# A change to a kernel

A Trainium2 kernel in raw Bass. Each change is traced through the code before it is run; then its result is given, and at the end why.

## The inputs

From the reference program:

~~~python
D_MODEL = 1024
BATCH = 1
SEQ = 1024
DEPTH = 1
DEC_BATCH = 8
DEC_SEQ = 16
PAST_LEN = 1024
CHUNK = 64
D_RNN = 1024
N_LRU_BLOCKS = 16
LRU_BLOCK = D_RNN // N_LRU_BLOCKS
CONV_W = 4
LRU_C = 8.0
SB_HEADS = 4
SB_HEAD_DIM = 128
SB_WIDTH = SB_HEADS * SB_HEAD_DIM
Q_BLOCK = 128
KEY_BLOCK = 128
ML_HEADS = 4
ML_QK_DIM = 64
ML_V_DIM = 128
ML_QK_WIDTH = ML_HEADS * ML_QK_DIM
ML_V_WIDTH = ML_HEADS * ML_V_DIM
N_BRANCH = 3
N_EXPERTS = 32
TOP_K = 4
D_FF = 512
SWIGLU_LIMIT = 7.0
SWIGLU_ALPHA = 1.702
MAX_GROUP_BLOCK = 1024
D_PLE = 256
DN_ALPHA = (2 * DEPTH) ** 0.25
DN_BETA = (8 * DEPTH) ** -0.25
LN_EPS = 1e-5
IN_WIDTHS = (D_RNN, D_RNN, SB_WIDTH, SB_WIDTH, SB_WIDTH, ML_QK_WIDTH, ML_QK_WIDTH,
             ML_V_WIDTH, ML_V_WIDTH, ML_HEADS, ML_HEADS, N_BRANCH * D_MODEL)
N_IN = sum(IN_WIDTHS)
F_GATE_OFF = sum(IN_WIDTHS[:10])
F32 = jnp.float32
kernel_name = 'hybrid_streaming_encoder_step'
~~~

The reference program's inputs, by name, type and shape:

~~~text
x_prompt: float32 [1, 1024, 1024]
x_sample: float32 [8, 16, 1024]
cache_sb_k: float32 [1, 8, 1024, 4, 128]
cache_sb_v: float32 [1, 8, 1024, 4, 128]
state_conv: float32 [1, 8, 3, 1024]
state_lru: float32 [1, 8, 1024]
state_mlstm_c: float32 [1, 8, 4, 64, 128]
state_mlstm_n: float32 [1, 8, 4, 64]
state_mlstm_m: float32 [1, 8, 4]
p_prompt: float32 [1, 1, 1024, 256]
p_sample: float32 [1, 8, 16, 256]
w_in: float32 [1, 1024, 8200]
b_in: float32 [1, 8200]
conv_w: float32 [1, 4, 1024]
conv_b: float32 [1, 1024]
lru_wr: float32 [1, 16, 64, 64]
lru_br: float32 [1, 1024]
lru_wi: float32 [1, 16, 64, 64]
lru_bi: float32 [1, 1024]
lru_lambda: float32 [1, 1024]
ml_norm_g: float32 [1, 512]
w_pa: float32 [1, 1024, 1024]
w_pb: float32 [1, 512, 1024]
w_pc: float32 [1, 512, 1024]
w_out: float32 [1, 1024, 1024]
ln1_g: float32 [1, 1024]
ln1_b: float32 [1, 1024]
router_w: float32 [1, 1024, 32]
router_b: float32 [1, 32]
exp_w1: float32 [1, 32, 1024, 1024]
exp_b1: float32 [1, 32, 1024]
exp_w2: float32 [1, 32, 512, 1024]
exp_b2: float32 [1, 32, 1024]
ple_w: float32 [1, 256, 1024]
ple_gate_w: float32 [1, 1024, 1024]
ple_gate_b: float32 [1, 1024]
ln2_g: float32 [1, 1024]
ln2_b: float32 [1, 1024]
~~~

## The kernel

This version passes the check below. Parts that the changes do not touch are left out, as marked.

~~~python
from contextlib import ExitStack, contextmanager
import numpy as np
import concourse.bass as bass
from concourse import mybir
F32 = mybir.dt.float32
I32 = mybir.dt.int32
U32 = mybir.dt.uint32
F32R = mybir.dt.float32r
ALU = mybir.AluOpType
ACT = mybir.ActivationFunctionType
AX_X = mybir.AxisListType.X
P = 128
D = 1024
DT = D // P
TP = 1024
NB, LS = 8, 16
TS = NB * LS
T = TP + TS
NT = T // P
# ... lines 20 to 28 left out
NE, TOPK, FF = 32, 4, 512
FT = FF // P
# ... lines 31 to 39 left out
SLOTS = 192
NSLOT = T * TOPK + NE * SLOTS
MAXBLK = NSLOT // SLOTS
# ... lines 43 to 48 left out
    def sem(name):
        owned.append(nc.alloc_semaphore(name))
        return owned[-1]
# ... lines 52 to 64 left out
        lo = ctx.enter_context(nc.sbuf_tensor("w_stream_low", [P, self.WR * 512], F32R, side="right"))
        self.raw, self.hi, self.lo = (t[:].rearrange("p (s n) -> p s n", n=512) for t in (raw, hi, lo))
        self.a_raw, self.a_hi, self.a_lo = (t[:, 0:3 * DT * P].rearrange("p (s k c) -> p s k c", s=3, k=DT)
                                            for t in (raw, hi, lo))
        sem = ctx.enter_context(stage_semaphores(nc))
# ... lines 70 to 118 left out
def stage_front(nc, g, x_hi, x_lo, stream):
    with ExitStack() as ctx:
        sem = ctx.enter_context(stage_semaphores(nc))
        x = ctx.enter_context(nc.sbuf_tensor("x_tokens", [P, NT, D], F32))
        rows = ctx.enter_context(nc.sbuf_tensor("vector_rows", [P, P], F32))
# ... lines 124 to 136 left out
        turned = sem("x_turned")
# ... lines 138 to 153 left out
        def part(t, n):
# ... lines 155 to 159 left out
        def _(sp):
            xp = g.x_prompt[0].rearrange("(i p) d -> i p d", p=P)
            for i in range(NT):
                sp.dma_start(x[:, i, :], xp[i] if i < NT - 1 else g.x_sample.rearrange("b t d -> (b t) d")
                             ).then_inc(x_in[i], 16)
                if i == 2:
                    for dst, src in loads:
                        sp.dma_start(dst, src).then_inc(rows_in, 16)
# ... lines 168 to 172 left out
        def _(pool):
            pool.memset(g.ident[:], 0.0).then_inc(filled, 1)
            pool.wait_ge(filled, 1)
            pool.affine_select(out=g.ident[:], in_=g.ident[:], compare_op=ALU.not_equal, fill=1.0,
                               base=0, pattern=[[-1, P]], channel_multiplier=1).then_inc(ident_ready, 1)
# ... lines 178 to 185 left out
            pool.affine_select(out=g.tri_neg[:], in_=g.tri_neg[:], compare_op=ALU.is_ge, fill=0.0,
                               base=0, pattern=[[-1, P]], channel_multiplier=1)
            pool.affine_select(out=g.tri_before[:], in_=g.tri_before[:], compare_op=ALU.is_ge, fill=0.0,
                               base=-1, pattern=[[1, P]], channel_multiplier=-1)
            pool.affine_select(out=g.strict[:], in_=g.strict[:], compare_op=ALU.is_ge, fill=0.0,
                               base=-1, pattern=[[1, P]], channel_multiplier=-1)
            pool.affine_select(out=g.strict_s[:], in_=g.strict_s[:], compare_op=ALU.is_ge, fill=0.0,
                               base=-1, pattern=[[1, P]], channel_multiplier=-1).then_inc(masks, 1)
            pool.affine_select(out=g.causal[:], in_=g.causal[:], compare_op=ALU.is_ge, fill=NEG,
                               base=0, pattern=[[1, P]], channel_multiplier=-1)
            pool.affine_select(out=g.causal_s[:], in_=g.causal_s[:], compare_op=ALU.is_ge, fill=NEG,
                               base=0, pattern=[[1, P]], channel_multiplier=-1).then_inc(masks, 1)
            pool.affine_select(out=g.sel[:], in_=g.sel[:], compare_op=ALU.not_equal, fill=1.0,
                               base=0, pattern=[[-1, H], [0, P]], channel_multiplier=1)
            pool.wait_ge(masks, 2)
            for tile, fill in ((g.strict_s, 0.0), (g.causal_s, NEG)):
                view = tile[:].rearrange("s (b t) -> s b t", t=LS)
                pool.affine_select(out=view, in_=view, compare_op=ALU.is_ge, fill=fill, base=0,
                                   pattern=[[-LS, NB], [0, LS]], channel_multiplier=1)
        @block.tensor
        def _(pe):
            pe.wait_ge(ident_ready, 1)
            for n, (i, q) in enumerate(units):
# ... lines 209 to 214 left out
                last.then_inc(turned, 1)
                if n == 9:
                    pe.wait_ge(rows_in, 16 * len(loads))
                    nc.tensor.transpose(g.bank[6][:, 0:P], rows[:], g.ident[:]).then_inc(row_turned, 1)
# ... lines 219 to 223 left out
        def _(act):
            for n in range(len(units)):
                act.wait_ge(turned, n + 1)
                nc.scalar.copy(part(x_hi, n), bank(n)).then_inc(high, 1)
# ... lines 228 to 260 left out
def stage_lru(nc, g, x_hi, x_lo, stream):
    order = [("x", 0)] + [piece for m in range(DT) for piece in (("x", m + 1), ("g", m)) if piece[1] < DT]
    at = {piece: n for n, piece in enumerate(order)}
    with ExitStack() as ctx:
        sem = ctx.enter_context(stage_semaphores(nc))
        def sb(name, shape, dt=F32):
            return ctx.enter_context(nc.sbuf_tensor(name, shape, dt))
# ... lines 268 to 406 left out
        def _(act):
# ... lines 408 to 420 left out
            def gate_tanh(m):
                for c, (lo, hi) in enumerate(CHUNKS3):
# ... lines 423 to 427 left out
                    for half in range(2):
                        rows, src = slice(64 * half, 64 * half + 64), slice(64 - 64 * half, 128 - 64 * half)
# ... lines 430 to 553 left out
def stage_ml_project(nc, g, x_hi, x_lo, turn, m, stream):
    NBK, R = 6, 3
# ... lines 556 to 558 left out
    with ExitStack() as ctx:
        sem = ctx.enter_context(stage_semaphores(nc))
        def sb(name, shape, dt=F32):
            return ctx.enter_context(nc.sbuf_tensor(name, shape, dt))
# ... lines 563 to 572 left out
        spare = k_tok[0:H].rearrange("h i d -> h (i d)")
# ... lines 574 to 601 left out
        turned = sem("g_turned")
# ... lines 603 to 683 left out
        def _(pe):
# ... lines 685 to 704 left out
            def turn_gates():
# ... lines 706 to 711 left out
                last.then_inc(turned, 1)
# ... lines 713 to 715 left out
                last.then_inc(turned, 1)
# ... lines 717 to 771 left out
        def _(dve):
# ... lines 773 to 825 left out
            dve.wait_ge(turned, 2)
# ... lines 827 to 847 left out
        def _(act):
            def gate_rows(q):
                act.wait_ge(gate_prod, q + 1)
                for c, (lo, hi) in enumerate(GATE_PARTS[q]):
                    for a, row in enumerate((ig, fg)):
                        part = 32 * a
# ... lines 854 to 905 left out
        sem = ctx.enter_context(stage_semaphores(nc))
        def sb(name, shape, dt=F32):
            return ctx.enter_context(nc.sbuf_tensor(name, shape, dt))
# ... lines 909 to 1039 left out
        sem = ctx.enter_context(stage_semaphores(nc))
# ... lines 1041 to 1043 left out
        p, half, par = self.units[u]
# ... lines 1045 to 1054 left out
def stage_sb_prompt(nc, g, qT, kT, v_tok, cache):
    units = [(h, qb) for h in range(H) for qb in (4, 3, 5, 2, 6, 1, 7, 0)]
    N, LAG, R, WR = len(units), 3, 4, 4
    groups = [(n, lo, min(lo + 4, qb + 1)) for n, (h, qb) in enumerate(units) for lo in range(0, qb + 1, 4)]
    group_of = [[i for i, (m, lo, hi) in enumerate(groups) if m == n] for n in range(N)]
    with ExitStack() as ctx:
        sem = ctx.enter_context(stage_semaphores(nc))
        def sb(name, shape):
            return ctx.enter_context(nc.sbuf_tensor(name, shape, F32))
# ... lines 1064 to 1145 left out
        def _(pool):
            for n, (h, qb) in enumerate(units):
                pool.wait_ge(sig_ready, n + 1)
                for tile, fill in ((stay, 1.0), (w, 0.0)):
                    part = tile[:, n % R, qb * P:(qb + 1) * P]
                    last = pool.affine_select(out=part, in_=part, compare_op=ALU.is_ge, fill=fill, base=-1,
                                              pattern=[[-1, P]], channel_multiplier=1)
                last.then_inc(masked, 1)
        @block.vector
        def _(dve):
            one = g.ones[:, 0:1]
            def scan(n):
                keys = (units[n][1] + 1) * P
                part = stay[:, n % R, 0:keys][:, ::-1]
# ... lines 1160 to 1174 left out
def stage_sb_sample(nc, g, qT, k_new, v_new, cache):
# ... lines 1176 to 1178 left out
    F, U, KR, VR = len(phases), len(units), cache.KR, cache.VR
    HW = HALF * P
    with ExitStack() as ctx:
        sem = ctx.enter_context(stage_semaphores(nc))
        def sb(name, shape):
            return ctx.enter_context(nc.sbuf_tensor(name, shape, F32))
# ... lines 1185 to 1233 left out
        def _(pool):
# ... lines 1235 to 1241 left out
            pool.affine_select(out=seg[:], in_=seg[:], compare_op=ALU.is_ge, fill=0.0, base=0,
                               pattern=[[-LS, NB]], channel_multiplier=1).then_inc(zeroed, 1)
            pool.wait_ge(zeroed, 3)
            pool.affine_select(out=seg[:], in_=seg[:], compare_op=ALU.is_ge, fill=0.0, base=LS - 1,
                               pattern=[[LS, NB]], channel_multiplier=-1).then_inc(seg_ready, 1)
            pool.memset(y_rows[:], 0.0).then_inc(zeroed, 1)
        @block.tensor
        def _(pe):
# ... lines 1250 to 1314 left out
            nc.tensor.transpose(g.bank[6][:, 0:P], g.strict_s[:], g.ident[:]).then_inc(mask_turned, 1)
# ... lines 1316 to 1386 left out
        def _(dve):
            one = g.ones[:, 0:1]
            def scan(f):
                p, half = phases[f]
                lo, hi = half * HW, (half + 1) * HW
                part = stay[:, p % 2, lo:hi][:, ::-1]
# ... lines 1393 to 1421 left out
            def new_left():
# ... lines 1423 to 1432 left out
                for p in range(G):
                    part = stay_new[:, p, ::-1]
# ... lines 1435 to 1462 left out
def stage_mlstm(nc, g, m, ycT, load_ahead):
    U, S_IN, E_M, G_W = range(4)
    A = HD + 1
    with ExitStack() as ctx:
        sem = ctx.enter_context(stage_semaphores(nc))
        def sb(name, shape):
            return ctx.enter_context(nc.sbuf_tensor(name, shape, F32))
# ... lines 1470 to 1558 left out
        def _(pool):
# ... lines 1560 to 1563 left out
            pool.affine_select(out=seg[:], in_=seg[:], compare_op=ALU.is_ge, fill=0.0, base=0,
                               pattern=[[-LS, NB]], channel_multiplier=1).then_inc(filled, 1)
            pool.wait_ge(filled, 3)
            pool.affine_select(out=seg[:], in_=seg[:], compare_op=ALU.is_ge, fill=0.0, base=LS - 1,
                               pattern=[[LS, NB]], channel_multiplier=-1).then_inc(filled, 1)
# ... lines 1569 to 1701 left out
        def _(dve):
# ... lines 1703 to 1767 left out
            for i in range(NT):
                for h in range(H):
                    part = hc[:, i, h * P:(h + 1) * P]
# ... lines 1771 to 1775 left out
        def sb(name, shape):
            return ctx.enter_context(nc.sbuf_tensor(name, shape, F32))
# ... lines 1778 to 1783 left out
        self.src = ((g.w_pa, DT, 0), (g.w_pb, H, 0), (g.w_pc, H, H))
# ... lines 1785 to 1793 left out
        for half in range(2):
# ... lines 1795 to 1811 left out
        half, k = divmod(n, DT)
        sp.dma_start(self.w[:, n % self.WR, :], self.source[:, k, half * 512:(half + 1) * 512]
                     ).then_inc(self.w_in[n % self.WR], 16)
def stage_mix(nc, g, mixT, yb, yc, early, out_early):
# ... lines 1816 to 1822 stand in the diff
            return ctx.enter_context(nc.sbuf_tensor(name, shape, dt))
        x_hi = sb("xT_chunk_high", [P, DT, CHUNK3], F32R)
# ... lines 1825 to 1832 left out
        sig = sb("gate_sigmoid", [P, RING, CHUNK3])
# ... lines 1834 to 1849 left out
        Y_PARTS = {0: (0, yb, 0), 1: (H, yc, 0), DT: (0, xa, 0), 2 * DT: (H, xa, H)}
# ... lines 1851 to 1870 left out
        def _(pe):
            for n, (c, r, m) in enumerate(units):
                if n >= NSET:
                    pe.wait_ge(mul_ready, n - NSET + 1)
# ... lines 1875 to 1895 left out
        def _(act):
# ... lines 1897 to 1903 left out
            def y_high_part(n):
                c = n // U
                to, src, first = Y_PARTS[n % U]
# ... lines 1907 to 1909 left out
                for k in range(H):
                    nc.scalar.copy(y_hi[:, to + k, :], src[:, first + k, cols]).then_inc(y_high, 1)
# ... lines 1912 to 1921 left out
            for n, (c, r, m) in enumerate(units):
# ... lines 1923 to 1930 left out
                if n >= RING:
                    act.wait_ge(mul_ready, n - RING + 1)
                    if adds(n - RING + 1):
                        act.wait_ge(add_ready, adds(n - RING + 1))
# ... lines 1935 to 1939 left out
        def _(dve):
# ... lines 1941 to 1945 left out
            def y_low_part(n):
                c = n // U
                to, src, first = Y_PARTS[n % U]
# ... lines 1949 to 1988 left out
def stage_out(nc, g, mixT, x1T, early, load_ahead):
    R, WR = 3, OutInputs.WR
    w, w_in = early.w, early.w_in
    pieces = [(half, k) for half in range(2) for k in range(DT)]
    with ExitStack() as ctx:
        sem = ctx.enter_context(stage_semaphores(nc))
        def sb(name, shape, dt=F32):
            return ctx.enter_context(nc.sbuf_tensor(name, shape, dt))
# ... lines 1997 to 2023 left out
        turned = sem("o_turned")
# ... lines 2025 to 2029 left out
        def _(sp):
# ... lines 2031 to 2034 left out
            for i in range(NT):
                if i >= R:
                    sp.wait_ge(x1_out[i % R], 16 * (i // R))
                    sp.wait_ge(turned, 2 * (i - R + 1))
                src = xp[i] if i < NT - 1 else g.x_sample.rearrange("b t d -> (b t) d")
                sp.dma_start(x[:, i % R, :], src).then_inc(x_in[i % R], 16)
                if i == 0:
                    for a, v in enumerate((g.ln1_g, g.ln1_b)):
                        sp.dma_start(norm[:, a, :], v.broadcast_to([P, D])).then_inc(norm_in, 16)
# ... lines 2044 to 2046 left out
        def _(pe):
            def turn(i):
# ... lines 2049 to 2052 left out
                for half in range(2):
# ... lines 2054 to 2059 left out
                    last.then_inc(turned, 1)
# ... lines 2061 to 2079 left out
        def _(dve):
# ... lines 2081 to 2094 left out
            for i in range(NT):
                s = i % R
                dve.wait_ge(x_in[s], 16 * (i // R + 1))
                for half in range(2):
                    n = 2 * i + half
                    part = x[:, s, half * 512:(half + 1) * 512]
# ... lines 2101 to 2122 left out
        def _(act):
            def move(i):
                for half in range(2):
                    n = 2 * i + half
                    act.wait_ge(turned, n + 1)
# ... lines 2128 to 2170 left out
        def sb(name, shape):
            return ctx.enter_context(nc.sbuf_tensor(name, shape, F32))
# ... lines 2173 to 2179 left out
        half, k = n // PIECES, n % PIECES
# ... lines 2181 to 2184 left out
        rows = self.g.p_prompt[0, 0, i * P:(i + 1) * P, :] if i < NT - 1 else self.g.p_sample[0].rearrange(
            "b t d -> (b t) d")
# ... lines 2187 to 2194 left out
def stage_route(nc, g, x1T, early):
    R = 3
    rw, rb, wr, p_tok, rw_in, w_in, p_in = (early.rw, early.rb, early.wr, early.p_tok, early.rw_in, early.w_in,
                                            early.p_in)
    with ExitStack() as ctx:
        sem = ctx.enter_context(stage_semaphores(nc))
        def sb(name, shape, dt=F32):
            return ctx.enter_context(nc.sbuf_tensor(name, shape, dt))
        cmp = sb("block_compare", [P, MAXBLK, NE])
# ... lines 2204 to 2218 left out
        before = sb("picked_before_tile", [P, NT + 1, NE])
        blocks = sb("blocks", [P, 4, NE])
        gsum = sb("gate_sum", [P, NT, 1])
        dest_f = sb("dest_f", [P, NT * TOPK])
        bid = sb("block_ids", [P, MAXBLK])
        ctl_f = sb("control_f", [P, 1 + MAXBLK])
        code = sb("pick_tokens_gates", [P, NT, TOPK, 2], I32)
        dest = sb("pick_slots", [P, NT * TOPK], I32)
        fill = sb("unused_slots", [P, NSLOT // 64, 2], I32)
# ... lines 2228 to 2231 left out
        bg = sb("ple_gate_bias", [P, D])
        pT_hi = sb("pT_high", [P, 2, T], F32R)
        pT_lo = sb("pT_low", [P, 2, T], F32R)
# ... lines 2235 to 2240 stand in the diff
        x_high = sem("t_x_high")
        x_split = sem("t_x_split")
# ... lines 2243 to 2269 left out
        scattered = sem("t_scattered")
# ... lines 2271 to 2281 left out
        def _(sp):
# ... lines 2283 to 2286 left out
                sp.dma_start(x1[:, n % R, :], g.x1_d[i * P:(i + 1) * P, half * 512:(half + 1) * 512]
                             ).then_inc(x1_in[n % R], 16)
# ... lines 2289 to 2294 stand in the diff
            sp.dma_start(g.table_d.rearrange("(p c) o -> p (c o)", p=64), fill[0:64].rearrange("p c o -> p (c o)")
                         ).then_inc(fill_out, 16)
# ... lines 2297 to 2299 left out
            for i in range(3, NT):
                sp.wait_ge(p_turned, (i - 3) // 2 + 1)
# ... lines 2302 to 2307 stand in the diff
            pool.wait_ge(b2_clear, 1)
            pool.memset(b2_p[:].bitcast(F32), 0.0).then_inc(b2_clear, 1)
# ... lines 2310 to 2312 left out
            pool.memset(fill[:, :, 1], 0).then_inc(ids_ready, 1)
            pool.iota(code[:, :, :, 0], pattern=[[P, NT], [0, TOPK]], base=0, channel_multiplier=1)
# ... lines 2315 to 2320 stand in the diff
            pool.wait_ge(gates_kept, 1)
            pool.wait_ge(w_split, 2 * PIECES)
            for i in range(NT):
                for k in range(TOPK):
                    c = i * TOPK + k
                    pool.indirect_dma_start(
                        out=g.table_d, out_offset=bass.IndirectOffsetOnAxis(ap=dest[:, c:c + 1], axis=0),
                        in_=code[:, i, k, :], in_offset=None).then_inc(scattered, 16)
            pool.wait_ge(scattered, 16 * NT * TOPK)
        @block.tensor
        def _(pe):
# ... lines 2332 to 2354 left out
            for i in range(NT):
# ... lines 2356 to 2358 left out
                for k in range(2):
                    last = nc.tensor.transpose(g.bank[6 + i // 2 % 2][:, (k * 2 + i % 2) * P:(k * 2 + i % 2 + 1) * P],
                                               p_tok[:, i % 3, k * P:(k + 1) * P], g.ident[:])
                if i % 2 or i == NT - 1:
                    last.then_inc(p_turned, 1)
                if i == 3:
                    pe.wait_ge(logit_moved, 3)
                    for j in range(NT):
# ... lines 2367 to 2372 stand in the diff
                    pe.wait_ge(mul_ready, n - 1)
                gate, proj = g.bank[2 + 2 * (n % 2)], g.bank[3 + 2 * (n % 2)]
                for k in range(PIECES):
# ... lines 2376 to 2379 left out
                    else:
                        if k == DT and half == 0:
                            pe.wait_ge(p_moved, i // 2 + 1)
                        hi, lo = (part[:, k - DT, i * P:(i + 1) * P] for part in (pT_hi, pT_lo))
# ... lines 2384 to 2388 left out
                        last.then_inc(w_free, 1)
# ... lines 2390 to 2395 stand in the diff
                                     start=True, stop=True).then_inc(rank_prod, 1)
                    turn_gates()
# ... lines 2398 to 2403 stand in the diff
                i, half = units[n]
# ... lines 2405 to 2443 left out
            for n, (i, half) in enumerate(units):
# ... lines 2445 to 2454 left out
                if n == 0:
                    for half in range(2):
# ... lines 2457 to 2459 left out
                        act.dma_start(g.residual_d[T + P:T + SLOTS, cols],
                                      pT_hi[0:SLOTS - P, half, 0:512].bitcast(F32)).then_inc(pad_out, 16)
# ... lines 2462 to 2465 left out
        def _(dve):
# ... lines 2467 to 2487 left out
            def add_residual(n):
# ... lines 2489 to 2498 left out
                part = x1[:, n % R, :]
# ... lines 2500 to 2541 left out
            nblk, upto, base, one = (blocks[:, a, :] for a in range(4))
            def count_blocks():
# ... lines 2544 to 2557 left out
                link(nc.vector.tensor_tensor(base, upto, nblk, ALU.subtract))
                link(nc.vector.tensor_scalar(base, base, float(SLOTS), None, ALU.mult))
            def place():
                link(nc.vector.tensor_tensor(rank[:], rank[:], base.unsqueeze(1).broadcast_to([P, NT, NE]), ALU.add))
                for k in range(TOPK):
# ... lines 2563 to 2566 left out
            def set_control():
                link(nc.vector.tensor_tensor(cmp[:], upto.unsqueeze(1).broadcast_to([P, MAXBLK, NE]),
                                             bid[:].unsqueeze(2).broadcast_to([P, MAXBLK, NE]), ALU.is_le))
                link(nc.vector.tensor_reduce(ctl_f[:, 1:], cmp[:], AX_X, ALU.add))
                link(nc.vector.tensor_scalar(ctl_f[:, 1:], ctl_f[:, 1:], float(NE - 1), None, ALU.min))
                link(nc.vector.tensor_scalar(bid[:, 0::2], bid[:, 0::2], upto[:, NE - 1:NE], None, ALU.is_lt))
# ... lines 2573 to 2578 stand in the diff
            rows_low(1)
            for c in range(5):
                n = min(2, NT - 2 * c)
                part = slice(2 * c * P, (2 * c + n) * P)
                dve.wait_ge(p_high, c + 1)
# ... lines 2584 to 2589 stand in the diff
                if n + 2 < len(units):
                    rows_low(n + 2)
# ... lines 2592 to 2596 left out
                    count_blocks()
                if n == 4:
# ... lines 2599 to 2604 stand in the diff
    HF = FF // 2
    GLU_LIMIT = float(np.float32(7.0 / (1.0 + np.exp(-1.702 * 7.0))))
    OUTS = ((6, 1, 0), (7, 1, 1), (4, 0, 0), (5, 0, 1))
    with ExitStack() as ctx:
        sem = ctx.enter_context(stage_semaphores(nc))
        def sb(name, shape, dt=F32):
            return ctx.enter_context(nc.sbuf_tensor(name, shape, dt))
        w1 = sb("expert_w1", [P, 2, DT, 2, HF])
        w2 = sb("expert_w2", [P, FT, D])
        w1_lo = sb("expert_w1_low", [P, 2, DT, 2, HF], F32R)
# ... lines 2615 to 2627 stand in the diff
        xgT = sb("slot_rowsT", [P, 2, DT, 2, SLOTS], F32R)
        hid = sb("gate_and_up", [P, 2, 2, SLOTS])
        low = sb("low_part_and_bias", [P, 2, 2, SLOTS])
        act_t = sb("expert_act", [P, 2, SLOTS])
        act_p = sb("expert_act_parts", [P, FT, 2 * SLOTS], F32R)
# ... lines 2633 to 2656 stand in the diff
        t_high = sem("e_t_high")
        t_moved = sem("e_t_moved")
# ... lines 2659 to 2687 left out
        def expert_of(eng, n):
            return eng.value_load(g.ctl[0:1, bass.ds(n + 1, 1)], min_val=0, max_val=NE - 1)
# ... lines 2690 to 2692 left out
        def _(sp):
            def load_w1(e, pair):
                src = g.exp_w1[0][bass.ds(e, 1)].rearrange("o (k p) n -> p (o k) n", p=P)
                for part in range(2):
                    lo = part * FF + pair * HF
                    sp.dma_start(w1[:, pair, :, part, :], src[:, :, lo:lo + HF]).then_inc(w1_in[pair], 16)
# ... lines 2699 to 2711 stand in the diff
            e = expert_of(sp, 1)
            sp.wait_ge(w1_split, 2)
            load_w1(e, 0)
            sp.wait_ge(w1_all_split, 1)
            load_w1(e, 1)
            def step(n, par, ahead):
# ... lines 2718 to 2721 left out
                if ahead == 2:
                    e2 = expert_of(sp, n + 2)
                    sp.wait_ge(w1_split, 3 * n + 5)
                    load_w1(e2, 0)
                    sp.wait_ge(w1_all_split, n + 2)
                    load_w1(e2, 1)
            each_block(sp, step)
        @block.gpsimd
        def _(pool):
            def wait(semaphore, value):
                pool.wait_ge(semaphore, value)
                pool.nop().then_inc(waits_passed, 1)
            def gather(n):
                pool.tensor_copy(idx[:], table[:, bass.ds(n, 1), 0:2].rearrange("p o r -> p (o r)")
                                 ).then_inc(idx_ready, 1)
                wait(idx_ready, n + 1)
                for r, (lo, rows) in enumerate(ROWS):
                    pool.indirect_dma_start(
                        out=xg[0:rows, r, :], out_offset=None, in_=g.x1_d,
                        in_offset=bass.IndirectOffsetOnAxis(ap=idx[0:rows, r:r + 1], axis=0)
                    ).then_inc(xg_in, 16)
            def keep_codes(n):
                pool.tensor_copy(out_idx[:], table[:, bass.ds(n, 1), 2:4].rearrange("p o r -> p (o r)")
                                 ).then_inc(codes_kept, 1)
                wait(codes_kept, n + 1)
            def w1_last_low_part(m):
                wait(w1_high, 4 * m + FT)
                pool.tensor_tensor(w1_chunk(w1_lo, FT - 1), w1_chunk(w1, FT - 1),
                                   w1_chunk(w1_hi, FT - 1).bitcast(F32), ALU.subtract).then_inc(w1_last_split, 1)
# ... lines 2751 to 2768 stand in the diff
            def step(n, par, ahead):
                if ahead:
                    wait(t_ready, 4 * n + 8)
                    if ahead == 2:
                        gather(n + 2)
                    w1_last_low_part(n + 1)
                keep_codes(n)
                wait(y_free, 4 * n + 8)
                for r, (lo, rows) in enumerate(ROWS):
                    pool.indirect_dma_start(
                        out=g.residual_d, out_offset=bass.IndirectOffsetOnAxis(ap=out_idx[0:rows, r:r + 1], axis=0),
                        in_=y[0:rows, r, :], in_offset=None, compute_op=ALU.add).then_inc(y_out, 16)
                wait(y_out, 32 * n + 32)
# ... lines 2782 to 2784 left out
        def _(pe):
            def turn_rows(m, q):
                pe.wait_ge(xg_in, 32 * m + 32)
                pe.wait_ge(t_moved, 4 * m + q + 1)
                for k in range(2):
                    for r, (lo, rows) in enumerate(ROWS):
                        f = 2 * q + k
                        last = nc.tensor.transpose(
                            g.bank[q % 2][:, (2 * k + r) * P:(2 * k + r + 1) * P],
                            xg[:, r, f * P:(f + 1) * P], g.ident[:])
# ... lines 2795 to 2812 stand in the diff
                n4 = 4 * n
                for f in range(FT):
                    if f < FT - 1:
# ... lines 2816 to 2821 left out
                    for part in range(2):
                        out = g.bank[2 + f % 2 * 2 + part]
                        for k in range(DT):
                            if f == 0 and part == 0 and k % 2 == 0:
                                pe.wait_ge(t_moved, n4 + k // 2 + 3)
                            hi, lo = (w1_chunk(tile, f)[:, k, part, :] for tile in (w1_hi, w1_lo))
                            nc.tensor.matmul(out[:, 0:2 * SLOTS], hi, xgT[:, par, k].rearrange("p a s -> p (a s)"),
# ... lines 2829 to 2834 left out
                for f in range(FT):
                    pe.wait_ge(w2_split, n4 + f + 1)
                    pe.wait_ge(act_split, n4 + f + 1)
                    for bank, r, half in OUTS:
                        lo, rows = ROWS[r]
# ... lines 2840 to 2842 left out
                        if r:
                            both = act_r1[:, f, :]
                            nc.tensor.matmul(out, both, w2_hi[:, f, cols], start=(f == 0), stop=False)
                            last = nc.tensor.matmul(out, both, w2_lo[:, f, cols], start=False, stop=(f == FT - 1))
                        else:
# ... lines 2848 to 2850 left out
                            last = nc.tensor.matmul(out, a_lo, w2_hi[:, f, cols], start=False, stop=(f == FT - 1))
                        if f == FT - 1:
                            last.then_inc(y_ready, 1)
            each_block(pe, step)
# ... lines 2855 to 2861 stand in the diff
                nc.scalar.copy(xgT[:, par, 2 * q:2 * q + 2, 0, :],
                               g.bank[q % 2][:].rearrange("p (k s) -> p k s", k=2)[:, :, 0:SLOTS]).then_inc(t_high, 1)
            for f in range(FT):
# ... lines 2865 to 2868 left out
            def step(n, par, ahead):
                n4 = 4 * n
                for f in range(FT):
                    act.wait_ge(h_ready, n4 + f + 1)
                    act.wait_ge(b1_picked, n + 1)
                    for part in range(2):
                        last = nc.scalar.activation(low[:, f % 2, part, :],
                                                    g.bank[2 + 2 * (f % 2) + part][:, SLOTS:2 * SLOTS],
                                                    ACT.Identity, bias=b1[:, par, part * FT + f:part * FT + f + 1])
# ... lines 2878 to 2892 left out
                for u, (bank, r, half) in enumerate(OUTS):
                    act.wait_ge(y_ready, n4 + u + 1)
                    cols = slice(half * 512, (half + 1) * 512)
                    if r:
                        nc.scalar.activation(y[0:S1, 1, cols], g.bank[bank][S1:2 * S1, :], ACT.Copy,
                                             scale=gate[S1:2 * S1, par, 1:2]).then_inc(y_low, 1)
# ... lines 2899 to 2901 left out
                if ahead:
                    w1_high_part(FT - 1, n + 1)
            each_block(act, step)
        @block.vector
        def _(dve):
            def w1_low_part(f, m4):
                dve.wait_ge(w1_high, m4 + f + 1)
                nc.vector.tensor_tensor(w1_chunk(w1_lo, f), w1_chunk(w1, f), w1_chunk(w1_hi, f).bitcast(F32),
                                        ALU.subtract).then_inc(w1_split, 1)
            def rows_low_part(par, m, q):
                dve.wait_ge(t_high, 4 * m + q + 1)
# ... lines 2913 to 2943 stand in the diff
                    for q in range(4):
                        rows_low_part(0, 0, q)
            def step(n, par, ahead):
                n4 = 4 * n
                e = expert_of(dve, n)
                nc.vector.tensor_copy(b1[:, par, :], b1T[:, bass.ds(e, 1), :].rearrange("p o f -> p (o f)")
                                      ).then_inc(b1_picked, 1)
                nc.vector.tensor_copy(gate[:, par, :], gate_table[:, bass.ds(n, 1), :].rearrange("p o r -> p (o r)")
# ... lines 2952 to 2954 left out
                for f in range(FT):
# ... lines 2956 to 2981 left out
                for u, (bank, r, half) in enumerate(OUTS[0:2]):
                    part = y[0:S1, r, half * 512:(half + 1) * 512]
                    dve.wait_ge(y_low, 2 * n + u + 1)
                    nc.vector.scalar_tensor_tensor(out=part, in0=g.bank[bank][0:S1, :], scalar=gate[0:S1, par, 1:2],
                                                   in1=part, op0=ALU.mult, op1=ALU.add).then_inc(y_free, 1)
# ... lines 2987 to 2989 left out
def stage_combine(nc, g):
    with ExitStack() as ctx:
        sem = ctx.enter_context(stage_semaphores(nc))
        def sb(name, shape):
            return ctx.enter_context(nc.sbuf_tensor(name, shape, F32))
# ... lines 2995 to 3012 left out
        def _(sp):
            for i in range(NT):
                sp.dma_start(res[:, i, :], g.residual_d[i * P:(i + 1) * P, :]).then_inc(res_in[i], 16)
                if i == 0:
                    for a, v in enumerate((g.ln2_g, g.ln2_b)):
                        sp.dma_start(norm[:, a, :], v.broadcast_to([P, D])).then_inc(norm_in, 16)
# ... lines 3019 to 3062 left out
def build_program(nc, i, o):
# ... lines 3064 to 3072 left out
    g.x1_d = nc.dram_tensor("x1_scratch", (T + 1, D), F32).ap()
    g.residual_d = nc.dram_tensor("residual_scratch", (T + SLOTS, D), F32).ap()
# ... lines 3075 to 3080 left out
    g.table_d = nc.dram_tensor("slot_table_scratch", (NSLOT, 2), I32).ap()
    with ExitStack() as ctx:
        def sb(name, shape, dt=F32):
            return ctx.enter_context(nc.sbuf_tensor(name, shape, dt))
        g.pair = bank_pairs(nc, ctx)
        g.bank = [g.pair[i // 2][:, i % 2, :] for i in range(8)]
# ... lines 3087 to 3092 stand in the diff
            g.ones, g.neg_ones, g.tri_neg, g.tri_before = (
# ... lines 3094 to 3168 left out
~~~

## The check

Each version is built for the chip and then run in the instruction-level simulator with its race detector on. The run must end, and the outputs must be finite and agree with the reference within bounds. A version can fail by a data race, a semaphore race, a deadlock, NaN or inf, wrong values, a read of memory that it has not written, or a refusal by the build. The simulator fills memory that was never written with NaN and refuses most reads of bytes that still belong to an earlier tile.

## Change 1, to the kernel above

~~~diff
--- before.py
+++ after.py
@@ -1816,7 +1816,7 @@
     ORDER = [(r, m) for r in (1, 2, 0) for m in range(DT)]
     C, U = len(CHUNKS3), len(ORDER)
     units = [(c, r, m) for c in range(C) for r, m in ORDER]
-    NSET, RING = 4, 4
+    NSET, RING = 4, 3
     with ExitStack() as ctx:
         sem = ctx.enter_context(stage_semaphores(nc))
         def sb(name, shape, dt=F32):
@@ -2235,6 +2235,22 @@
         x1 = sb("x1_rows", [P, R, 512])
         t = sb("ple_work", [P, 3, 512])
         lgT = t[0:NE].rearrange("p a n -> p (a n)")[:, 0:T]
+        b1_rows = cmp[:, NT * TOPK:NT * TOPK + 2 * P // NE, :].rearrange("p (a b) e -> p a (b e)", a=2)
+        place_of = sb("slot_place", [P, 2])
+        unused = sb("slot_unused", [P, MAXBLK])
+        spare = cmp[0:MAXBLK].rearrange("p b e -> p (b e)")
+        table_rows = spare[:, 0:2 * SLOTS]
+        table_f = spare[:, 2 * SLOTS:4 * SLOTS].rearrange("b (a s) -> b a s", a=2)
+        SLOT_ROWS = ((0, P), (P, SLOTS - P))
+        b1_in = sem("t_b1_in")
+        b1_turned = sem("t_b1_turned")
+        b1_moved = sem("t_b1_moved")
+        table_clear = sem("t_table_clear")
+        table_in = sem("t_table_in")
+        table_cast = sem("t_table_cast")
+        table_turned = sem("t_table_turned")
+        tokens_moved = sem("t_tokens_moved")
+        unused_ready = sem("t_unused_ready")
         w_high = sem("t_w_high")
         w_split = sem("t_w_split")
         w_free = sem("t_w_free")
@@ -2289,6 +2305,9 @@
             for a in range(3):
                 sp.dma_start(b2_raw[a * NE:(a + 1) * NE, :], g.exp_b2[0]).then_inc(b2_in, 16)
             sp.dma_start(bg[:], g.ple_gate_b.broadcast_to([P, D])).then_inc(bg_in, 16)
+            for half in range(2):
+                sp.dma_start(b1_rows[:, half, :], g.exp_b1[0].rearrange("e (f p) -> (e f) p", p=P)
+                             [half * P:(half + 1) * P, :]).then_inc(b1_in, 16)
             for n in range(R):
                 load_rows(n)
             sp.wait_ge(ids_ready, 1)
@@ -2302,6 +2321,9 @@
                 early.load_p(sp, i)
             for n in range(R, len(units)):
                 load_rows(n)
+            sp.wait_ge(scattered, 16 * NT * TOPK)
+            sp.dma_start(table_rows.bitcast(I32), g.table_d.rearrange("(b s) o -> b (s o)", s=SLOTS)
+                         ).then_inc(table_in, 16)
         @block.gpsimd
         def _(pool):
             pool.memset(gate_T[:].bitcast(F32), 0.0).then_inc(b2_clear, 1)
@@ -2315,6 +2337,12 @@
             pool.iota(eid[:], pattern=[[1, NE]], base=0, channel_multiplier=0, allow_small_or_imprecise_dtypes=True)
             pool.iota(bid[:], pattern=[[1, MAXBLK]], base=0, channel_multiplier=0,
                       allow_small_or_imprecise_dtypes=True).then_inc(ids_ready, 1)
+            pool.iota(place_of[:], pattern=[[P, 2]], base=0, channel_multiplier=1,
+                      allow_small_or_imprecise_dtypes=True).then_inc(table_clear, 1)
+            pool.wait_ge(table_clear, 1)
+            pool.memset(g.gate_table[:], 0.0).then_inc(table_clear, 1)
+            pool.wait_ge(table_clear, 2)
+            pool.memset(g.table[:], T).then_inc(table_clear, 1)
             pool.wait_ge(fill_out, 16)
             pool.wait_ge(ids_ready, 2)
             pool.wait_ge(dest_ready, 1)
@@ -2367,6 +2395,10 @@
                         last = nc.tensor.transpose(g.bank[0][:, j * NE:(j + 1) * NE], lgT[:, j * P:(j + 1) * P],
                                                    g.ident[0:NE, 0:NE])
                     last.then_inc(logit_prod, 1)
+                    pe.wait_ge(b1_in, 32)
+                    for j in range(2):
+                        last = nc.tensor.transpose(g.bank[1][:, j * P:(j + 1) * P], b1_rows[:, j, :], g.ident[:])
+                    last.then_inc(b1_turned, 1)
             for n, (i, half) in enumerate(units):
                 pe.wait_ge(x_split, n + 1)
                 if n >= 2:
@@ -2390,6 +2422,7 @@
                 last.then_inc(prod, 1)
                 if n == 1:
                     pe.wait_ge(picked_ready, 1)
+                    pe.wait_ge(b1_moved, 2)
                     nc.tensor.matmul(g.bank[0][:, 0:NT * NE], g.tri_before[:], picked[:].rearrange("p i e -> p (i e)"),
                                      start=True, stop=True).then_inc(rank_prod, 1)
                     nc.tensor.matmul(g.bank[1][:, 0:NT * NE], g.ones[:], picked[:].rearrange("p i e -> p (i e)"),
@@ -2398,6 +2431,11 @@
                     bias_rows(0)
                 if n:
                     bias_rows(n)
+            pe.wait_ge(table_cast, 1)
+            for a in range(2):
+                for r, (lo, rows) in enumerate(SLOT_ROWS):
+                    nc.tensor.transpose(g.bank[a][0:rows, r * 64:r * 64 + MAXBLK], table_f[:, a, lo:lo + rows],
+                                        g.ident[0:MAXBLK, 0:MAXBLK]).then_inc(table_turned, 1)
         @block.scalar
         def _(act):
             def rows_high(n):
@@ -2573,6 +2611,32 @@
                 link(nc.vector.tensor_reduce(ctl_f[:, 0:1], bid[:, 0::2], AX_X, ALU.add))
                 link(nc.vector.tensor_scalar(ctl_f[:, 0:1], ctl_f[:, 0:1], 1.0, None, ALU.subtract))
                 link(nc.vector.tensor_copy(g.ctl[:], ctl_f[:]))
+            def move_b1():
+                dve.wait_ge(b1_turned, 1)
+                turned = g.bank[1][:, 0:2 * P].rearrange("p (e f) -> p e f", e=NE)
+                nc.vector.tensor_copy(g.b1T[:, :, 0:FT], turned[:, :, 0:FT]).then_inc(b1_moved, 1)
+                nc.vector.tensor_scalar(g.b1T[:, :, FT:], turned[:, :, FT:], 1.0, None, ALU.add).then_inc(b1_moved, 1)
+            def cast_table():
+                dve.wait_ge(table_in, 16)
+                words = table_rows.rearrange("b (s a) -> b a s", a=2)
+                nc.vector.tensor_copy(table_f[:, 0, :], words[:, 0, :].bitcast(I32))
+                nc.vector.tensor_copy(table_f[:, 1, :], words[:, 1, :]).then_inc(table_cast, 1)
+            def keep_table():
+                dve.wait_ge(table_clear, 3)
+                for r, (lo, rows) in enumerate(SLOT_ROWS):
+                    tokens = g.bank[0][0:rows, r * 64:r * 64 + MAXBLK]
+                    dve.wait_ge(table_turned, r + 1)
+                    nc.vector.tensor_copy(g.table[0:rows, :, r], tokens).then_inc(tokens_moved, 1)
+                    nc.vector.tensor_scalar(unused[0:rows, :], tokens, T - 0.5, None, ALU.is_gt).then_inc(unused_ready, 1)
+                    dve.wait_ge(unused_ready, r + 1)
+                    dve.wait_ge(tokens_moved, r + 1)
+                    nc.vector.scalar_tensor_tensor(out=g.table[0:rows, :, 2 + r], in0=unused[0:rows, :],
+                                                   scalar=place_of[0:rows, r:r + 1], in1=tokens, op0=ALU.mult,
+                                                   op1=ALU.add)
+                dve.wait_ge(table_turned, 4)
+                nc.vector.tensor_copy(g.gate_table[:, :, 0], g.bank[1][:, 0:MAXBLK])
+                for lo in (0, SLOTS - P):
+                    nc.vector.tensor_copy(g.gate_table[lo:lo + SLOTS - P, :, 1], g.bank[1][0:SLOTS - P, 64:64 + MAXBLK])
             rows_low(0)
             for n in range(PIECES):
                 weight_low(n)
@@ -2584,6 +2648,7 @@
                 nc.vector.tensor_tensor(pT_lo[:, :, part],
                                         g.bank[6 + c % 2][:].rearrange("p (k t) -> p k t", k=2)[:, :, 0:n * P],
                                         pT_hi[:, :, part].bitcast(F32), ALU.subtract).then_inc(p_moved, 1)
+            move_b1()
             pick()
             for n in range(len(units)):
                 add_bias(n)
@@ -2599,6 +2664,9 @@
                     place()
                 if n == 5:
                     set_control()
+                if n == 2 * NT - 2:
+                    cast_table()
+            keep_table()
 def stage_experts(nc, g):
     S0, S1 = P, SLOTS - P
     ROWS = ((0, S0), (S0, S1))
@@ -2615,13 +2683,9 @@
         w2_lo = sb("expert_w2_low", [P, FT, D], F32R)
         w1_hi = sb("expert_w1_high", [P, 2, DT, 2, HF], F32R)
         w2_hi = sb("expert_w2_high", [P, FT, D], F32R)
-        b1T = sb("expert_b1T", [P, NE, DT])
+        b1T, table, gate_table = g.b1T, g.table, g.gate_table
         b1 = sb("expert_b1", [P, 2, DT])
-        table = sb("slot_table", [P, MAXBLK, 4], I32)
-        gate_table = sb("slot_gate_table", [P, MAXBLK, 2])
         gate = sb("slot_gates", [P, 2, 2])
-        place = sb("slot_place", [P, 2])
-        unused = sb("slot_unused", [P, MAXBLK])
         out_idx = sb("slot_rows_out", [P, 2], I32)
         idx = sb("slot_tokens", [P, 2], I32)
         xg = sb("slot_rows", [P, 2, D])
@@ -2633,24 +2697,13 @@
         act_hi, act_r1 = act_p[:, :, 0:SLOTS], act_p[:, :, S0:S0 + 2 * S1]
         act_lo = (act_p[:, :, SLOTS + S1:], act_p[:, :, SLOTS:SLOTS + S1])
         y = sb("expert_y", [P, 2, D])
-        b1_rows = y[:, 0, 0:2 * P].rearrange("p (a c) -> p a c", a=2)
-        table_rows = y[0:MAXBLK, 1, 0:2 * SLOTS]
-        table_f = y[0:MAXBLK, 1, 2 * SLOTS:4 * SLOTS].rearrange("b (a s) -> b a s", a=2)
-        b1_in = sem("e_b1_in")
-        table_in = sem("e_table_in")
-        table_cast = sem("e_table_cast")
-        table_turned = sem("e_table_turned")
-        table_ready = sem("e_table_ready")
         rows_cleared = sem("e_rows_cleared")
-        place_ready = sem("e_place_ready")
-        unused_ready = sem("e_unused_ready")
         gate_picked = sem("e_gate_picked")
         idx_ready = sem("e_idx_ready")
         codes_kept = sem("e_codes_kept")
-        b1_turned = sem("e_b1_turned")
-        b1_moved = sem("e_b1_moved")
         b1_picked = sem("e_b1_picked")
         xg_in, y_out = (sem(f"e_{n}") for n in ("xg_in", "y_out"))
+        w1_first_in = sem("e_w1_first_in")
         w1_in = [sem(f"e_w1_in{pair}") for pair in range(2)]
         w2_in = sem("e_w2_in")
         t_ready = sem("e_t_ready")
@@ -2699,13 +2752,12 @@
             def load_w2(e):
                 sp.dma_start(w2[:], g.exp_w2[0][bass.ds(e, 1)].rearrange("o (k p) n -> p (o k) n", p=P)
                              ).then_inc(w2_in, 16)
-            sp.dma_start(table_rows.bitcast(I32), g.table_d.rearrange("(b s) o -> b (s o)", s=SLOTS)
-                         ).then_inc(table_in, 16)
-            for half in range(2):
-                sp.dma_start(b1_rows[:, half, :], g.exp_b1[0].rearrange("e (f p) -> (e f) p", p=P)
-                             [half * P:(half + 1) * P, :]).then_inc(b1_in, 16)
             e = expert_of(sp, 0)
-            load_w1(e, 0)
+            src = g.exp_w1[0][bass.ds(e, 1)].rearrange("o (k p) n -> p (o k) n", p=P)
+            for f, landed in enumerate((w1_first_in, w1_in[0])):
+                for part in range(2):
+                    lo = part * FF + f * P
+                    sp.dma_start(w1[:, 0, :, part, f * P:(f + 1) * P], src[:, :, lo:lo + P]).then_inc(landed, 16)
             sp.wait_ge(xg_in, 32)
             load_w1(e, 1)
             load_w2(e)
@@ -2751,18 +2803,9 @@
                 wait(w1_last_split, m + 1)
                 wait(w1_split, 3 * m + 3)
                 pool.nop().then_inc(w1_all_split, 1)
-            pool.iota(place[:], pattern=[[P, 2]], base=0, channel_multiplier=1,
-                      allow_small_or_imprecise_dtypes=True).then_inc(place_ready, 1)
-            wait(place_ready, 1)
-            pool.memset(gate_table[:], 0.0).then_inc(place_ready, 1)
-            wait(place_ready, 2)
-            pool.memset(table[:], T).then_inc(rows_cleared, 1)
-            wait(rows_cleared, 1)
+            gather(0)
             pool.memset(xg[S1:P, 1, :], 0.0).then_inc(rows_cleared, 1)
-            wait(rows_cleared, 2)
             pool.nop().then_inc(y_left, 1)
-            pool.wait_ge(table_ready, 7)
-            gather(0)
             pool.wait_ge(t_ready, 4)
             gather(1)
             w1_last_low_part(0)
@@ -2795,18 +2838,7 @@
                 last.then_inc(t_ready, 1)
             for s, credits in ((t_moved, 2), (h_free, 2), (y_free, 4)):
                 nc.tensor.nop().then_inc(s, credits)
-            pe.wait_ge(b1_in, 32)
-            for half in range(2):
-                last = nc.tensor.transpose(g.bank[2][:, half * P:(half + 1) * P], b1_rows[:, half, :], g.ident[:])
-            last.then_inc(b1_turned, 1)
-            pe.wait_ge(table_cast, 1)
-            for a in range(2):
-                for r, (lo, rows) in enumerate(ROWS):
-                    nc.tensor.transpose(g.bank[3 + 2 * a + r][0:rows, 0:MAXBLK], table_f[:, a, lo:lo + rows],
-                                        g.ident[0:MAXBLK, 0:MAXBLK]).then_inc(table_turned, 1)
-            pe.wait_ge(b1_moved, 2)
-            pe.wait_ge(table_ready, 7)
-            pe.wait_ge(rows_cleared, 2)
+            pe.wait_ge(rows_cleared, 1)
             for q in range(4):
                 turn_rows(0, q)
             def step(n, par, ahead):
@@ -2855,7 +2887,10 @@
         @block.scalar
         def _(act):
             def w1_high_part(f, m):
-                act.wait_ge(w1_in[f // 2], 32 * m + 32)
+                if f == 0 and isinstance(m, int):
+                    act.wait_ge(w1_first_in, 32)
+                else:
+                    act.wait_ge(w1_in[f // 2], 32 * m + 32)
                 nc.scalar.copy(w1_chunk(w1_hi, f), w1_chunk(w1, f)).then_inc(w1_high, 1)
             def rows_high_part(par, m, q):
                 act.wait_ge(t_ready, 4 * m + q + 1)
@@ -2913,31 +2948,6 @@
                 hi, lo = (xgT[:, par, 2 * q:2 * q + 2, a, :] for a in range(2))
                 nc.vector.tensor_tensor(lo, g.bank[q % 2][:].rearrange("p (k s) -> p k s", k=2)[:, :, 0:SLOTS],
                                         hi.bitcast(F32), ALU.subtract).then_inc(t_moved, 1)
-            dve.wait_ge(table_in, 16)
-            words = table_rows.rearrange("b (s a) -> b a s", a=2)
-            nc.vector.tensor_copy(table_f[:, 0, :], words[:, 0, :].bitcast(I32))
-            nc.vector.tensor_copy(table_f[:, 1, :], words[:, 1, :]).then_inc(table_cast, 1)
-            dve.wait_ge(rows_cleared, 1)
-            for r, (lo, rows) in enumerate(ROWS):
-                tokens = g.bank[3 + r][0:rows, 0:MAXBLK]
-                dve.wait_ge(table_turned, r + 1)
-                nc.vector.tensor_copy(table[0:rows, :, r], tokens).then_inc(table_ready, 1)
-                nc.vector.tensor_scalar(unused[0:rows, :], tokens, T - 0.5, None, ALU.is_gt).then_inc(unused_ready, 1)
-                dve.wait_ge(unused_ready, r + 1)
-                nc.vector.scalar_tensor_tensor(out=table[0:rows, :, 2 + r], in0=unused[0:rows, :],
-                                               scalar=place[0:rows, r:r + 1], in1=tokens, op0=ALU.mult, op1=ALU.add
-                                               ).then_inc(table_ready, 1)
-                dve.wait_ge(table_ready, 2 * r + 2)
-            dve.wait_ge(table_turned, 4)
-            nc.vector.tensor_copy(gate_table[:, :, 0], g.bank[5][:, 0:MAXBLK]).then_inc(table_ready, 1)
-            for lo in (0, S1):
-                nc.vector.tensor_copy(gate_table[lo:lo + S1, :, 1], g.bank[6][0:S1, 0:MAXBLK]).then_inc(table_ready, 1)
-            dve.wait_ge(table_ready, 7)
-            dve.wait_ge(b1_turned, 1)
-            turned = g.bank[2][:, 0:2 * P].rearrange("p (e f) -> p e f", e=NE)
-            nc.vector.tensor_copy(b1T[:, :, 0:FT], turned[:, :, 0:FT]).then_inc(b1_moved, 1)
-            nc.vector.tensor_scalar(b1T[:, :, FT:], turned[:, :, FT:], 1.0, None, ALU.add).then_inc(b1_moved, 1)
-            dve.wait_ge(b1_moved, 2)
             for f in range(FT - 1):
                 w1_low_part(f, 0)
                 if f == 0:
@@ -3087,6 +3097,9 @@
         g.ident, g.eps = sb("ident", [P, P]), sb("ln_eps", [P, 1])
         g.gates = sb("expert_gates", [P, NT * TOPK])
         g.ctl = sb("loop_control", [P, 1 + MAXBLK], I32)
+        g.table = sb("slot_table", [P, MAXBLK, 4], I32)
+        g.gate_table = sb("slot_gate_table", [P, MAXBLK, 2])
+        g.b1T = sb("expert_b1T", [P, NE, D // P])
         with ExitStack() as trunk:
             def tb(name, shape):
                 return trunk.enter_context(nc.sbuf_tensor(name, shape, F32))
~~~

### Trace

1. The diff, hunk by hunk.
- `stage_mix`: `RING` goes from 4 to 3; `sig` shrinks, `NSET` stays 4.
- `stage_route` buffers: `b1_rows`, `table_rows` and `table_f` become views of `cmp`; new tiles `place_of`, `unused`; nine new semaphores.
- Route SP: two loads into `b1_rows` (`b1_in`); at the end a load of `table_rows` behind `scattered` (`table_in`).
- Route Pool: iota `place_of`, memsets of `g.gate_table` and `g.table` (`table_clear` 1, 2, 3).
- Route PE: b1 transposes into `bank[1]` at `i == 3`; wait `b1_moved` 2 at `n == 1`; four table transposes into `bank[0]` and `bank[1]` at the end (`table_turned`).
- Route DVE: `move_b1`, `cast_table` at `n == 16`, `keep_table`.
- `stage_experts`: table and b1 preparation removed; the first `w1` load is split over `w1_first_in` and `w1_in[0]`; `gather(0)` moves first; `rows_cleared` counts 1.
- `build_program`: `g.table`, `g.gate_table`, `g.b1T` become global tiles.

2. Constants. T = 1152, NT = 9, NSLOT = 4608 + 6144 = 10752, MAXBLK = 56. `cmp` is [128, 56, 32], 1792 floats per partition. `b1_rows` takes rows 36 to 43, floats 1152 to 1407. `table_rows` takes floats 0 to 383 and `table_f` floats 384 to 767 on partitions 0 to 55. The three views are disjoint and in bounds. The globals add 896 + 448 + 1024 bytes; the SBUF total cannot be formed from the printed lines.

3. `RING = 3`. ACT waits `mul_ready >= n - RING + 1` and `add_ready` before it rewrites a `sig` slot. For n = 3 that is `mul_ready >= 1`, the product of unit 0, which read slot 0. PE at n = 4 waits for the same count. Both waits point backwards in n, so no cycle shows. The DVE indexing of `sig` is left out.

4. `b1_rows` against `set_control`, which writes all of `cmp`. The chain is: load, `pe.wait_ge(b1_in, 32)`, transposes, `b1_turned`, `dve.wait_ge(b1_turned, 1)` in `move_b1`, and only later `set_control` at n = 5 on DVE. The semaphore chain puts the PE reads before that write. Other users of `cmp` in `pick` are left out.

5. `bank[1]`, first use. The matmul `g.bank[1][:, 0:NT * NE]` at `n == 1` overwrites what `move_b1` reads. `pe.wait_ge(b1_moved, 2)` stands before it and both DVE reads increment `b1_moved`, so it is ordered. PE waits `logit_moved` 3 before the `i == 3` block; which bank those logits used is left out. DVE reaches `move_b1` after the `p_high` loop, and PE raises `b1_turned` at i = 3 needing only SP loads issued early. No cycle.

6. The table load into `cmp`. SP waits `scattered >= 16 * 9 * 4 = 576`, the full count of 36 scatters, so the DRAM read follows every scatter. The destination is a separate question. `set_control` writes `cmp[:]` and then reads it in `tensor_reduce(ctl_f[:, 1:], cmp[:], ...)` at n = 5, covering floats 0 to 383 of partitions 0 to 55. What orders the DMA write after that? The printed Pool waits right before the scatters are `fill_out`, `ids_ready`, `dest_ready`, `gates_kept`, `w_split`. `place()` runs at n = 4, before `set_control`, and `w_split` comes from `weight_low`, before the unit loop. These give no order, provided `dest_ready` rises in `place()`.

7. SP's own program order supplies another path. The wait on `scattered` follows `for n in range(R, len(units)): load_rows(n)`, with R = 3 and 18 units (`n == 2 * NT - 2` is 16). Slot `x1[:, n % R, :]` is reused, so `load_rows(17)` cannot be issued until unit 14 has released its slot. DVE reads `x1` in `add_residual`, and for unit 14 that comes after n = 5 in DVE's loop. `set_control`'s instructions are wrapped in `link`. The wait line inside `load_rows` and the body of `link` are left out, so this closure is likely but not printed. No failure follows from the printed lines.

8. Deadlock around `cast_table`. DVE at n = 16 blocks on `table_in`, which needs SP past `load_rows(17)`. DVE calls `rows_low(n + 2)`, so `rows_low(17)` comes at n = 15; `load_rows(17)` waits for unit 14 to release its slot, which needs nothing from DVE after n = 14. The scatters depend on events at n = 4 or before. PE waits `table_cast` after its last unit; unit 17 needs `x_split` 18 (raised at n = 15) and `mul_ready` 16. DVE at n = 17 needs PE's unit 17, which does not wait on the table. The chain ends.

9. Table transposes and the banks. All four now share two banks. Order of issue: count 1 is `bank[0][0:128, 0:56]`, count 2 is `bank[0][0:64, 64:120]`, count 3 is `bank[1][0:128, 0:56]`, count 4 is `bank[1][0:64, 64:120]`. Each increments `table_turned`, and PE has no wait between them. Before the change each transpose had its own bank, `3 + 2 * a + r`.

10. `keep_table`, trip r = 0: `dve.wait_ge(table_turned, 1)`, then `tensor_copy(g.table[0:rows, :, r], tokens)` reads `bank[0]`, partitions 0 to 127, columns 0 to 55. The second transpose writes `bank[0]`, partitions 0 to 63, columns 64 to 119, and only count 2 marks its end. Is the read ordered with that write? DVE waits for count 1 only; PE waits on neither `tokens_moved` nor `unused_ready`. Earlier DVE waits (`table_clear` 3, `prod`) say nothing about it. The columns differ, but the Trainium skill, "PSUM — Partial Sum Buffer", states that two engines in one bank and quadrant collide even at disjoint columns, and that guards go by bank and quadrant. Quadrants 0 and 1 are shared. The three r = 0 reads of `tokens` are unordered with transpose 2: a bank conflict.

11. Trip r = 1 waits count 2, after both `bank[0]` writes. The `bank[1]` reads wait count 4. Both are closed. Who last read `bank[0]` and `bank[1]` before these transposes is partly left out.

12. Operands. `scalar_tensor_tensor` has one PSUM input, `in1=tokens`, and SBUF inputs starting at partition 0. The PSUM writes are fp32. `table_clear` 3 puts the Pool fills before DVE's writes. Legal as printed.

13. `stage_experts`. For m = 0, f = 0 waits `w1_first_in` 32 and f = 1 waits `w1_in[0]` 32, from two DMAs each; later blocks keep `32 * m + 32`. If `isinstance(m, int)` also held for a later block, the wait would be too weak; `each_block` is left out. The memset covers `xg[64:128, 1]`, disjoint from the gather's `xg[0:64, 1]`, and PE waits `rows_cleared` 1. The `y_left` nop lost its preceding wait, but `y` no longer holds staging data.

14. Weighing. The missing order in step 10 is in the printed lines and holds on every schedule, although real overlap depends on timing: DVE may still be busy with unit 17 when the short second transpose ends. Steps 7 and 13 are possible faults resting on unseen lines. The forecast is a PSUM bank conflict on `bank[0]` in `keep_table`, reported as a data race, with a pass possible if only actual overlap is flagged.

Verdict before the run: it fails with a data race (chance of passing: 33 in 100).

### Result

The version failed with a data race.

~~~text
PsumBankConflict: PSUM bank conflict (core 0): DVE READ(banks0_1) and the earlier PE WRITE(banks0_1) both use PSUM bank 0, partitions 0-31, and nothing orders them: the earlier instruction is PE instruction #8277 and engine DVE is only synchronized with PE instructions through #8276.
Prior Instruction I-15446 :  PE Matmult out=[dt.float32@banks0_1_set+64:[[1024, 64], [1, 56]]] in=[dt.float32@ident_set:[[128, 56], [1, 56]], dt.float32@block_compare_set+512:[[1792, 56], [1, 64]]] start_tensor_calc=True stop_tensor_calc=True is_transpose=True tile_size=(64, 64) tile_position=(0, 0)  update:S[t_table_turned]++1
Current Instruction I-16041 : DVE TensorCopy wait:S[t_table_turned]>=1 out=[dt.int32@slot_table_set:[[224, 128], [4, 56]]] in=[dt.float32@banks0_1_set:[[1024, 128], [1, 56]]]  update:S[t_tokens_moved]++1
~~~

## Trying a fix

Step 10 found it: I-15446 is transpose 2, PE #8277, writing bank 0 at offset 64; I-16041 is the r = 0 copy, synchronized through #8276 by count 1. The reads need count 2; a wider DVE wait supplies it, with no new PE wait or semaphore.

~~~diff
--- before.py
+++ after.py
@@ -2626,5 +2626,5 @@
                 for r, (lo, rows) in enumerate(SLOT_ROWS):
                     tokens = g.bank[0][0:rows, r * 64:r * 64 + MAXBLK]
-                    dve.wait_ge(table_turned, r + 1)
+                    dve.wait_ge(table_turned, len(SLOT_ROWS))
                     nc.vector.tensor_copy(g.table[0:rows, :, r], tokens).then_inc(tokens_moved, 1)
                     nc.vector.tensor_scalar(unused[0:rows, :], tokens, T - 0.5, None, ALU.is_gt).then_inc(unused_ready, 1)
~~~

Both trips now wait for count 2, after which PE writes only bank 1, read behind count 4. PE waits for nothing in keep_table, so no cycle arises. The remaining risks were hidden behind the stop: the unguarded reuse of unused between trips, the unprinted last users of bank 1, and the reworked first w1 load in stage_experts. A pass is more likely than not. Chance of passing: 77 in 100.

The patched version failed with a data race.

~~~text
RaceCondition: Single-core race (core 0)
WRITE(slot_unused) without proper synchronization with prior op READ(slot_unused) which is DVE instruction #1336, but this WRITE is only synchronized with DVE instructions through #1335.
Prior Instruction I-16045 : DVE TensorScalarPtr wait:S[t_tokens_moved]>=1 out=[dt.int32@slot_table_set+2:[[224, 128], [4, 56]]] in=[dt.float32@slot_unused_set:[[56, 128], [1, 56]], dt.float32@slot_place_set:[[2, 128], [1, 1]], dt.float32@banks0_1_set:[[1024, 128], [1, 56]]] op0=AluOpType.mult reverse0=False op1=AluOpType.add reverse1=False apply_transpose=False is_tensor_scalar_addr=False is_scalar_tensor_tensor=True is_tensor_tensor_scan=False negate_second_output=False 
[cut]
~~~

### A second try, on top of the first

The bank conflict is gone; the first try's cause held, and a second fault that it hid now shows. The prior op, DVE #1336 (I-16045), is the r = 0 `scalar_tensor_tensor`, which reads `unused`. The current instruction is cut off, but the next write of `unused` is the r = 1 `tensor_scalar`. Recounted, the r = 0 copy is #1334 and the r = 0 `tensor_scalar` #1335; waiting `unused_ready` 1 synchronizes through #1335. The `scalar_tensor_tensor` increments nothing, so no wait can cover it. The change dropped its `table_ready` increment and the wait for `2 * r + 2`. The repair restores both on `tokens_moved`: copies bring it to 1 and 3, `scalar_tensor_tensor` to 2 and 4. The wait between copy and use therefore becomes `2 * r + 1`. A second `unused` buffer would also do, but costs SBUF.

~~~diff
--- before.py
+++ after.py
@@ -2630,8 +2630,9 @@
                     nc.vector.tensor_scalar(unused[0:rows, :], tokens, T - 0.5, None, ALU.is_gt).then_inc(unused_ready, 1)
                     dve.wait_ge(unused_ready, r + 1)
-                    dve.wait_ge(tokens_moved, r + 1)
+                    dve.wait_ge(tokens_moved, 2 * r + 1)
                     nc.vector.scalar_tensor_tensor(out=g.table[0:rows, :, 2 + r], in0=unused[0:rows, :],
                                                    scalar=place_of[0:rows, r:r + 1], in1=tokens, op0=ALU.mult,
-                                                   op1=ALU.add)
+                                                   op1=ALU.add).then_inc(tokens_moved, 1)
+                    dve.wait_ge(tokens_moved, 2 * r + 2)
                 dve.wait_ge(table_turned, 4)
                 nc.vector.tensor_copy(g.gate_table[:, :, 0], g.bank[1][:, 0:MAXBLK])
~~~

Trip 1 starts after trip 0's read of `unused` has completed. Each wait follows the instruction that supplies its count, 1 to 4, all on DVE, so no deadlock arises. The final `gate_table` writes are disjoint. Left as risks are the first `w1` load, the moved `gather(0)` and the order between stages in `stage_experts`, none of which this run is shown to have reached. A pass is likely. Chance of passing: 82 in 100.

The patched version passed the check.

The pass confirms both repairs in the check; the patched version was not run on a chip. It cures the missing orders. The last trip's wait for 4 adds order that `unused` does not need. Try 2's "so no wait can cover it" is false: a wait for `tokens_moved` 2 after the `r = 1` copy would cover the earlier read too. No run tested the `2 * r + 1` hunk alone.

## Why change 1 failed

The bank rule comes from the Trainium skill, "PSUM — Partial Sum Buffer": two engines may not touch one bank and quadrant at once, even at disjoint columns. Before the change, `g.bank[3 + 2 * a + r]` gave each transpose its own bank, so a count per transpose was enough.

For `unused` the rule is that the check does not take DVE's program order as order between a read and a later overwrite: a completion must be waited for. `table_ready` supplied it before.

A chip is exposed to the bank fault: when the two overlap, that page gives a `PSUM_COLLISION` error and wrong read data. How often they overlap is not run. Whether a chip would let the later overwrite of `unused` disturb the earlier read was not run either.

The trace in hindsight. Step 10 decided the first run. No step looked at the reuse of `unused` between the trips, which showed once the bank conflict was mended. Step 8's "raised at n = 15" agrees with the printed call `rows_low(n + 2)` in the unit loop of 18 units; the line that raises `x_split` is left out. Step 6 goes too far in placing `w_split` before the unit loop: the printed lines there call `weight_low` for `PIECES` pieces, while Pool waits for `2 * PIECES`, and what raises the rest is left out, so its "no order" is not supported, and neither is step 8's "events at n = 4 or before". Step 5's "needing only SP loads issued early" is false: PE also passes `pe.wait_ge(logit_moved, 3)` before it raises `b1_turned`. The doubt in step 14 is settled: the message flags missing order, not actual overlap. Steps 3, 4, 5, 6, 7, 8, 11 and 13 rested on left-out lines. The patched version keeps the lines doubted in steps 7 and 13 unchanged, so the checker finds no fault there; that settles nothing about the chip.

To carry over. When PE outputs that had separate PSUM banks are packed into one bank, recheck every per-piece wait: a reader must be ordered against every PE write to that bank and quadrant, even where the columns differ, here by waiting for the count of the last one. When a semaphore is removed, list every order that it gave, reuse of a buffer on the same engine included.
